# Attention slots: first-group value projection moved to the end of odd slots, with its transpose deferred to the next projection

A Trainium2 kernel in Tile, reviewed for correctness before it was run.

## The reference

~~~python
import math
import jax, jax.numpy as jnp
from jax import lax
import numpy as np
D_MODEL = 1024
BATCH = 1
SEQ = 512
DEPTH = 1
PLE_DIM = 256
D_FF = 2816
C_CONV = D_MODEL
CONV_WIDTH = 31
HEAD_DIM = 128
HEADS_PER_GROUP = 4
GROUPS = ((128, 1), (512, 4), (2048, 16))
N_GROUPS = len(GROUPS)
N_HEADS = HEADS_PER_GROUP * N_GROUPS
ATTN_W = N_HEADS * HEAD_DIM
ATTN_OUT_W = HEADS_PER_GROUP * HEAD_DIM
Q_BLOCK = 128
ROPE_THETA = 10000.0
EPS = 1e-6
NEG = -1e30
IN_SPLITS = (2 * C_CONV, ATTN_W, ATTN_W, ATTN_W, 2 * D_MODEL)
IN_W = sum(IN_SPLITS)
kernel_name = "hybrid_gated_conv_dilated_attn_block"
def rms_norm(x, g):
    xf = x.astype(jnp.float32)
    y = xf * lax.rsqrt(jnp.mean(xf * xf, axis=-1, keepdims=True) + EPS)
    return (y * g.astype(jnp.float32)).astype(x.dtype)
def layer_norm(x, g, b):
    xf = x.astype(jnp.float32)
    mu = jnp.mean(xf, axis=-1, keepdims=True)
    var = jnp.mean(jnp.square(xf - mu), axis=-1, keepdims=True)
    y = (xf - mu) * lax.rsqrt(var + EPS)
    return (y * g.astype(jnp.float32) + b.astype(jnp.float32)).astype(x.dtype)
def swiglu(x, w_gate, w_up, w_down):
    return (jax.nn.silu(x @ w_gate) * (x @ w_up)) @ w_down
def rotary(t, cos, sin):
    t1, t2 = jnp.split(t, 2, axis=-1)
    return jnp.concatenate([t1 * cos - t2 * sin, t2 * cos + t1 * sin], axis=-1).astype(t.dtype)
def dilated_window_attention(q, k, v, dilation, steps):
    b, s, h, hd = q.shape
    L = s // dilation
    nb = -(-L // Q_BLOCK)
    Lp = nb * Q_BLOCK
    def to_strided(t):
        t = t.reshape(b, L, dilation, h, hd).transpose(0, 2, 3, 1, 4)
        t = jnp.pad(t, ((0, 0), (0, 0), (0, 0), (0, Lp - L), (0, 0)))
        return t.reshape(b, dilation, h, nb, Q_BLOCK, hd)
    def with_prev(t):
        prev = jnp.concatenate([jnp.zeros_like(t[:, :, :, :1]), t[:, :, :, :-1]], axis=3)
        return jnp.concatenate([prev, t], axis=4)
    qb = to_strided(q)
    kw = with_prev(to_strided(k))
    vw = with_prev(to_strided(v))
    scores = jnp.einsum('bdhnqc,bdhnkc->bdhnqk', qb, kw).astype(jnp.float32) * (hd ** -0.5)
    qi = jnp.arange(Q_BLOCK)[:, None]
    ki = jnp.arange(2 * Q_BLOCK)[None, :]
    dist = qi + Q_BLOCK - ki
    k_abs = jnp.arange(nb)[:, None, None] * Q_BLOCK - Q_BLOCK + ki[None]
    valid = (dist >= 0)[None] & (dist <= steps)[None] & (k_abs >= 0)
    scores = jnp.where(valid, scores, NEG)
    m = jnp.max(scores, axis=-1, keepdims=True)
    e = jnp.exp(scores - m)
    den = jnp.sum(e, axis=-1)
    o = jnp.einsum('bdhnqk,bdhnkc->bdhnqc', e, vw.astype(jnp.float32)) / den[..., None]
    lse = m[..., 0] + jnp.log(den)
    o = o.reshape(b, dilation, h, Lp, hd)[:, :, :, :L].transpose(0, 3, 1, 2, 4).reshape(b, s, h, hd)
    lse = lse.reshape(b, dilation, h, Lp)[..., :L].transpose(0, 3, 1, 2).reshape(b, s, h)
    return o.astype(q.dtype), lse
def conformer_conv(a_glu, w_dw, b_dw, g_ln, b_ln, w_out):
    a, gate = jnp.split(a_glu, 2, axis=-1)
    a = a * jax.nn.sigmoid(gate)
    a = lax.conv_general_dilated(
        a, w_dw[:, None, :].astype(a.dtype), window_strides=(1,),
        padding=[(CONV_WIDTH - 1, 0)],
        dimension_numbers=('NWC', 'WIO', 'NWC'),
        feature_group_count=C_CONV) + b_dw
    a = jax.nn.silu(layer_norm(a, g_ln, b_ln))
    return a @ w_out
def setup_inputs(seed: int = 0) -> dict:
    key = jax.random.key(seed)
    ks = iter(jax.random.split(key, 32))
    f32 = jnp.float32
    def w(shape, fan_in, scale=1.0):
        return jax.random.normal(next(ks), shape, f32) * (scale * fan_in ** -0.5)
    def gain(shape):
        return 1.0 + 0.02 * jax.random.normal(next(ks), shape, f32)
    def bias(shape):
        return 0.02 * jax.random.normal(next(ks), shape, f32)
    x = jax.random.normal(next(ks), (BATCH, SEQ, D_MODEL), f32)
    p = jax.random.normal(next(ks), (DEPTH, BATCH, SEQ, PLE_DIM), f32)
    positions = jnp.broadcast_to(jnp.arange(SEQ, dtype=jnp.int32)[None], (BATCH, SEQ))
    L = DEPTH
    return {
        "x": x, "p": p, "positions": positions,
        "g_ffn1": gain((L, D_MODEL)),
        "w_ffn1_gate": w((L, D_MODEL, D_FF), D_MODEL),
        "w_ffn1_up": w((L, D_MODEL, D_FF), D_MODEL),
        "w_ffn1_down": w((L, D_FF, D_MODEL), D_FF),
        "g_mix": gain((L, D_MODEL)),
        "w_in": w((L, D_MODEL, IN_W), D_MODEL),
        "w_dw": w((L, CONV_WIDTH, C_CONV), CONV_WIDTH),
        "b_dw": bias((L, C_CONV)),
        "g_conv_ln": gain((L, C_CONV)),
        "b_conv_ln": bias((L, C_CONV)),
        "w_conv_out": w((L, C_CONV, D_MODEL), C_CONV),
        "w_attn_out": w((L, ATTN_OUT_W, D_MODEL), ATTN_OUT_W),
        "w_mix_out": w((L, D_MODEL, D_MODEL), D_MODEL),
        "g_ffn2": gain((L, D_MODEL)),
        "w_ffn2_gate": w((L, D_MODEL, D_FF), D_MODEL),
        "w_ffn2_up": w((L, D_MODEL, D_FF), D_MODEL),
        "w_ffn2_down": w((L, D_FF, D_MODEL), D_FF),
        "g_ple": gain((L, D_MODEL)),
        "w_ple_gate": w((L, D_MODEL, D_MODEL), D_MODEL),
        "w_ple_proj": w((L, PLE_DIM, D_MODEL), PLE_DIM),
        "g_final": gain((D_MODEL,)),
    }
def reference(x, p, positions, g_ffn1, w_ffn1_gate, w_ffn1_up, w_ffn1_down, g_mix, w_in,
              w_dw, b_dw, g_conv_ln, b_conv_ln, w_conv_out, w_attn_out, w_mix_out,
              g_ffn2, w_ffn2_gate, w_ffn2_up, w_ffn2_down, g_ple, w_ple_gate, w_ple_proj,
              g_final):
    b, s, _ = x.shape
    inv_freq = ROPE_THETA ** (-jnp.arange(0, HEAD_DIM, 2, dtype=jnp.float32) / HEAD_DIM)
    ang = positions.astype(jnp.float32)[..., None] * inv_freq
    cos = jnp.cos(ang)[:, :, None, :].astype(x.dtype)
    sin = jnp.sin(ang)[:, :, None, :].astype(x.dtype)
    split_pts = list(np.cumsum(IN_SPLITS)[:-1])
    h = x
    for i in range(DEPTH):
        h = h + 0.5 * swiglu(rms_norm(h, g_ffn1[i]), w_ffn1_gate[i], w_ffn1_up[i], w_ffn1_down[i])
        u = rms_norm(h, g_mix[i])
        z = u @ w_in[i]
        a_glu, q, k, v, gate_logits = jnp.split(z, split_pts, axis=-1)
        y_conv = conformer_conv(a_glu, w_dw[i], b_dw[i], g_conv_ln[i], b_conv_ln[i], w_conv_out[i])
        q = rotary(q.reshape(b, s, N_HEADS, HEAD_DIM), cos, sin)
        k = rotary(k.reshape(b, s, N_HEADS, HEAD_DIM), cos, sin)
        v = v.reshape(b, s, N_HEADS, HEAD_DIM)
        outs, lses = [], []
        for gi, (window, dilation) in enumerate(GROUPS):
            hs = slice(gi * HEADS_PER_GROUP, (gi + 1) * HEADS_PER_GROUP)
            o_g, lse_g = dilated_window_attention(q[:, :, hs], k[:, :, hs], v[:, :, hs],
                                                  dilation, window // dilation)
            outs.append(o_g)
            lses.append(lse_g)
        alpha = jax.nn.softmax(jnp.stack(lses, axis=0), axis=0)
        o = jnp.sum(alpha[..., None].astype(q.dtype) * jnp.stack(outs, axis=0), axis=0)
        y_attn = o.reshape(b, s, ATTN_OUT_W) @ w_attn_out[i]
        g_a, g_b = jnp.split(jax.nn.sigmoid(gate_logits), 2, axis=-1)
        h = h + (g_a * y_conv + g_b * y_attn) @ w_mix_out[i]
        h = h + 0.5 * swiglu(rms_norm(h, g_ffn2[i]), w_ffn2_gate[i], w_ffn2_up[i], w_ffn2_down[i])
        gate = jax.nn.sigmoid(rms_norm(h, g_ple[i]) @ w_ple_gate[i])
        h = h + gate * (p[i] @ w_ple_proj[i])
    return rms_norm(h, g_final)
_drawn_inputs = setup_inputs
def setup_inputs(seed=0):
    import zlib
    import numpy as np
    out = dict(_drawn_inputs(seed))
    spreads = {}
    factors = {'g_ffn1': 6.951,
     'g_mix': 7.745,
     'b_dw': 39.76,
     'g_conv_ln': 190.581,
     'b_conv_ln': 184.285,
     'g_ffn2': 29.745,
     'g_ple': 200.0,
     'g_final': 22.633,
     'w_ple_gate': 17.519,
     'p': 3.375,
     'w_ple_proj': 3.372}
    for name, (base, spread) in spreads.items():
        noise = np.random.default_rng([zlib.crc32(name.encode()), seed]).standard_normal(out[name].shape)
        drawn = base * np.exp(spread * noise) if base else spread * noise
        out[name] = __import__('jax').numpy.asarray(drawn.astype(out[name].dtype))
    for name, factor in factors.items():
        out[name] = (out[name] * factor).astype(out[name].dtype)
    return out
~~~

## The kernel before

This version passed the check below.

Parts that the change does not touch are left out, as marked.

~~~python
import math
from contextlib import ExitStack
import numpy as np
import concourse.bass as bass
import concourse.tile as tile
from concourse import mybir
from concourse._compat import with_exitstack
F32 = mybir.dt.float32
F32R = mybir.dt.float32r
I32 = mybir.dt.int32
AF = mybir.ActivationFunctionType
OP = mybir.AluOpType
AX = mybir.AxisListType
PSUM = bass.MemoryType.PSUM
P = 128
S = 512
D = 1024
DF = 2816
KD = D // P
KF = DF // P
NB = S // P
HD = 128
NSLOT = 4
NG = 3
TAPS = 31
EPS = 1e-6
NEG = -1e30
ISQ = HD ** -0.5
DILATIONS = (1, 4, 16)
V_G1, V_GM, V_G2, V_GP, V_GF, V_BDW, V_GLN, V_BLN = (8 * i for i in range(8))
V_DW = 64
C_M = (0, 256, 768, 1280)
MAGIC = float(0x5F3759DF)
NT = 61
SLAB = 1024
NW = 16
RAW = 4
AHEAD = 2
N_NORM = {"1": ((0, 1, 2), (0, 1, 7)), "2": ((0, 0, 6), (0, 1, 3))}
BEHIND = 1.0
LATE = 2
HOLD = 4
LEAD = {"T4": 5, "B11": 3, "B21": 3}
NEXT = 3
EARLIER = 4
FORMS_ = True
FIRST = True
MORE = 1
SUMS = 2
A11, A12, A21, A22 = range(4)
PRODUCTS = ("B11", "B21", "T2", "T1", "T3", "B22", "T4")
MIXED = ("B11", "T1", "T2", "B22", "T3", "B21", "T4")
EARLY = 2
ROUNDS = ((0, 2), (2, 3), (5, 3), (8, 3))
PLAN = (("gu", 2), ("gu", 3), ("gu", 4), ("gu", 5), ("dn", 1, 0), ("dn", 1, 1), ("gu", 6), ("gu", 7), ("gu", 8),
        ("dn", 2, 0), ("dn", 2, 1), ("gu", 9), ("gu", 10), ("dp", 0), ("dn", 3, 0), ("dn", 3, 1))
BY_ = False
N_FORM = 10
N_LAST = 3
N_FIRST = 7
AFTER_M = {"B11": 0, "T1": 3, "T2": 3, "B22": 2, "T3": 2, "B21": 2, "T4": 2}
AFTER = {"B11": 1, "B21": 1, "T2": 1, "T1": 1, "T3": 2, "B22": 2}
TABLES = {"B21": 1, "T3": 1, "B22": 1, "T1": 1}
TABLES_P = 1
TABLES_D = {"B21": 1, "T3": 1, "B22": 1, "T4": 1}
QUOTA = {"T4": 2, "B11": 3, "B21": 2, "T2": 1, "T1": 3, "T3": 3, "B22": 3}
POOL_MIX = False
POOL_SUMS = False
POOLED = ("win", "v", "ao", "co")
RAISED = ("dp", "v0")
BY_DMA = ("B11", "B21", "T4")
N_GLU = (0, 0) + (6,) * 14
N_QK = ((2, 0, 1),) * 6
N_V0, N_V = 4, 1
N_TURN = 6
N_SOON = 2
N_GATE = 6
N_WARM = 10
def _pieces():
    rest, out = 2.0 * math.pi, []
    for _ in range(4):
        e = math.floor(math.log2(rest)) - 11
        p = math.floor(rest / 2.0 ** e) * 2.0 ** e
        out.append(p)
        rest -= p
    return out
TWO_PI = _pieces()
ROUND = 12582912.0
def chunks(j):
    for at, k in ROUNDS:
        if at <= j < at + k:
            return at + j, at + j + k
def ffn_order(n):
    out = [("gq", n, j, q) for j in range(EARLY) for q in range(4)]
    for step in PLAN:
        if step[0] == "dp":
            out += [("dp", n, step[1], m) for m in range(0, KD, 2)]
        else:
            out += [(n, step, q) for q in PRODUCTS]
    return out
def slab_order():
    out = []
    out += ffn_order("1")
    for c in range(KD):
        out += [("win", 8 + c), ("win", c)]
    for s in range(NSLOT):
        out += [("v0", s)]
        for g in range(NG):
            out += [("win", 16 + 4 * g + s), ("win", 28 + 4 * g + s)]
        out += [("v", s, j) for j in range(0 if s % 2 else 4)]
    out += [("win", 48 + m) for m in range(KD)]
    out += [("win", 40 + m) for m in range(KD)]
    out += [("ao", j) for j in range(4)]
    out += [("co", m) for m in range(KD)]
    out += [("m", ("mx", g), q) for g in range(2) for q in MIXED]
    out += ffn_order("2")
    out += [("pT",), ("pp", 0), ("pp", 1)]
    out += [("pg", m) for m in range(KD)]
    return out
@with_exitstack
def block_kernel(ctx: ExitStack, tc: tile.TileContext, a, out):
    nc = tc.nc
    V, A, PE, G = nc.vector, nc.scalar, nc.tensor, nc.gpsimd
    FORMS = G if FORMS_ else V
    const = ctx.enter_context(tc.tile_pool(name="const", bufs=1))
    act = ctx.enter_context(tc.tile_pool(name="act", bufs=1))
    wts = ctx.enter_context(tc.tile_pool(name="wts", bufs=1))
    small = ctx.enter_context(tc.tile_pool(name="small", bufs=1))
    psum = ctx.enter_context(tc.tile_pool(name="psum", bufs=1, space=PSUM))
    dram = ctx.enter_context(tc.tile_pool(name="dram", bufs=1, space=bass.MemoryType.DRAM))
    ctx.enter_context(tc.manual_schedule())
    count = [0]
    def name(n):
        count[0] += 1
        return f"{n}_{count[0]}"
    def T(n, dt=F32, w=S):
        return act.tile([P, w], dt, name=name(n), tag="t", bufs=NT)
    def by_class(t):
        return t.rearrange("p (i c) -> p c i", c=NB)
    def classes(t):
        return t.rearrange("p (c i) -> p c i", c=NB)
    def by_block(t):
        return t.rearrange("p (c b i) -> p b c i", c=NB, b=NB)
    def blocks(t):
        return t.rearrange("p (b c i) -> p b c i", c=NB, b=NB)
    def bank(n="ps", tag="ps"):
        return psum.tile([P, S], F32, name=name(n), tag=tag, bufs=6 if tag == "ps" else 2)
    def tiny(n, w):
        return small.tile([P, w], F32, name=name(n), tag=f"tiny{w}", bufs=10)
    order = slab_order()
    state = {"load": 0, "sum": 0, "early": 0, "split": 0, "use": 0}
    raws, halves = {}, {}
    def quarter(n, step, q):
        x_, y = divmod(q, 2)
        if step[0] == "gu":
            w = a["w_ffn%s_%s" % (n, ("gate", "up")[x_])]
            return [w[c][:, y * S:(y + 1) * S] for c in chunks(step[1])]
        if step[0] == "mx":
            return [a["w_mix_out"][4 * x_ + 2 * step[1] + i][:, y * S:(y + 1) * S] for i in range(2)]
        at, k = ROUNDS[step[1]]
        at = (2 * at + y * k) * P
        return [a["w_ffn%s_down" % n][4 * x_ + 2 * step[2] + i][:, at:at + k * P] for i in range(2)]
    def source(key):
        kind = key[0]
        if kind == "pT":
            return a["pT"]
        if kind == "pg":
            return a["w_ple_gate"][:, :, key[1] * P:(key[1] + 1) * P].rearrange("m p i -> p m i")
        n = {"win": "w_in", "ao": "w_attn_out", "co": "w_conv_out", "pg": "w_ple_gate",
             "pp": "w_ple_proj"}[kind]
        return a[n][key[1]]
    def sources(key):
        if key[0] == "v0":
            return [(slice(2 * j, 2 * j + 2), slice(0, HD), blocks_of(a["w_v"][key[1], j], 2)[:, :, :HD])
                    for j in range(4)]
# ... lines 176 to 189 left out
    def places(t, srcs):
        for ks, cs, src in srcs:
            yield t[:, cs] if ks is None else blocks_of(t, SLAB // cols(srcs))[:, ks, cs], src
    def cols(srcs):
        return max(c.stop for _, c, _ in srcs)
    def by_dma(key):
        return product(key) in BY_DMA or key[0] in POOLED + RAISED or key[0] == "gq" and key[2] > 0
    def product(key):
        return key[2] if key[0] in ("1", "2", "m") else None
    def W(n, dt=F32):
        return wts.tile([P, SLAB], dt, name=name(n), tag="w", bufs=NW)
    def fetch(srcs, first_=False, hold=False):
# ... lines 202 to 204 left out
        for to, src in places(r, srcs):
            (G if first_ else nc.sync).dma_start(to, src)
        return r if srcs[0][0] is not None else r[:, :cols(srcs)]
    def row_of(srcs):
        at, out = 0, []
# ... lines 210 to 214 left out
    def load_one(hold=False):
        i = state["load"]
        key = order[i]
        q = product(key)
        if key[0] == "gq" or q is None:
            raws[i] = fetch(sources(key), first_=key[0] in POOLED or key[0] == "gq" and by_dma(key), hold=hold)
        elif q == "B11":
            for z in (A21, A22, A11):
                quarters[key[:2], z] = fetch(row_of(quarter(key[0], key[1], z)))
        elif q == (MIXED if key[0] == "m" else PRODUCTS)[1]:
            quarters[key[:2], A12] = fetch(row_of(quarter(key[0], key[1], A12)))
        state["load"] = i + 1
    def sum_one():
        i = state["sum"]
        state["sum"] = i + 1
        q = product(order[i])
        if q is None:
            return
        def z(k, pop=False):
# ... lines 234 to 237 left out
        E = G if POOL_SUMS and k[1][0] == "dn" or POOL_MIX and k[0] == "m" else V
        if q in PRODUCTS[:4] and E is V:
            spend(0, 0.17 + w * 0.001)
        if k[0] == "m" and q != "B11":
            if q == "T1":
                r = mixed.pop((k, 1))
                mixed[k, 2] = W("s2")[:, :w]
                E.tensor_sub(mixed[k, 2], r, z(A11))
            elif q == "T2":
                r = mixed.pop((k, 2))
                mixed[k, 4] = W("s4")[:, :w]
                E.tensor_sub(mixed[k, 4], z(A12), r)
            elif q == "B22":
                r = mixed.pop((k, 4))
                s3 = z(A21, True)
                E.tensor_sub(s3, z(A11, True), s3)
                mixed[k, 3] = s3
            elif q == "T3":
                r = mixed.pop((k, 3))
            elif q == "B21":
                r = z(A12, True)
            else:
# ... lines 260 to 263 left out
        if q == "B11":
# ... lines 265 to 267 left out
            E.tensor_add(mixed[k, 1], z(A21), z(A22))
        elif q == "B21":
            r = z(A12)
            mixed[k, 2] = W("s2")[:, :w]
            E.tensor_sub(mixed[k, 2], mixed[k, 1], z(A11))
        elif q == "T2":
            r = mixed[k, 2]
            s3 = z(A21, True)
            E.tensor_sub(s3, z(A11, True), s3)
            mixed[k, 3] = s3
        elif q == "T1":
            r = mixed.pop((k, 1))
            mixed[k, 4] = W("s4")[:, :w]
            E.tensor_sub(mixed[k, 4], z(A12, True), mixed.pop((k, 2)))
        elif q == "T3":
            r = mixed.pop((k, 3))
        elif q == "B22":
            r = mixed.pop((k, 4))
        else:
# ... lines 287 to 313 left out
    def split_one():
        i = state["split"]
        if i in halves:
            state["split"] = i + 1
            return
        r, q, kind = raws.pop(i), product(order[i]), order[i][0]
        if q is not None:
            w = r.shape[-1]
            h, l = W("wh", F32R)[:, :w], W("wl", F32R)[:, :w]
# ... lines 323 to 325 left out
            halves[i] = h, l
        elif kind == "pg":
            hs, ls, low = [], [], W("wl", F32R)
            for c in range(2):
# ... lines 330 to 336 left out
        else:
# ... lines 338 to 341 left out
            V.tensor_sub(l, r, h.bitcast(F32))
        state["split"] = i + 1
    def ahead(what, one, to):
        while state[what] < min(to, len(order)):
            one()
    def soon_(i, to):
        while state["early"] < min(to + 1, len(order)):
            j = state["early"]
            lead = EARLIER if order[i][0] not in ("1", "2", "m") else NEXT
            if j - i > (LEAD.get(product(order[j]), 9) if product(order[j]) else lead):
                break
            early_one()
    def slab(key):
# ... lines 355 to 357 left out
        more, sums = (1, 1) if key[0] == "gq" else (MORE, SUMS)
        ahead_ = AHEAD + (key[0] == "co" and key[1] >= 3)
        for j in range(i + 1, i + ahead_ + sums + 1):
            ahead("load", load_one, j + 1)
            ahead("sum", sum_one, j + 1)
            soon_(i, j)
            ahead("split", split_one, min(j, i + ahead_) + 1)
        if state["early"] < len(order) and product(order[state["early"]]) == "T4":
            soon_(i, i + LEAD["T4"])
        ahead("load", load_one, i + ahead_ + RAW + 1)
# ... lines 368 to 370 left out
    def mm3(ps, wh, wl, xh, xl, start, stop, part=False):
        PE.matmul(ps, wh, xh, start=start, stop=False, skip_group_check=part)
        PE.matmul(ps, wh, xl, start=False, stop=False, skip_group_check=part)
        PE.matmul(ps, wl, xh, start=False, stop=stop, skip_group_check=part)
    def unit(ps, key, xs, ks=range(KD), beside={}):
        h, l = slab(key)
        for k in ks:
            if k in beside:
                beside[k]()
            c = slice(k * P, (k + 1) * P)
            mm3(ps, h[:, c], l[:, c], xs[k][0], xs[k][1], k == ks[0], k == ks[-1])
    def split(src, n, scale=None, w=S):
        h, l = T(n + "h", F32R), T(n + "l", F32R)
        hh, ll = h[:, :w], l[:, :w]
        if scale is None:
            A.activation(hh, src, AF.Copy)
            V.tensor_sub(ll, src, hh.bitcast(F32))
# ... lines 388 to 391 left out
    gx = const.tile([P, V_DW + KD * S], F32, name="gx")
    gains, res = gx[:, :V_DW], gx[:, V_DW:]
    taps = const.tile([P, KD * TAPS], F32, name="taps")
    ident = const.tile([P, P], F32, name="ident")
    freq = const.tile([P, 1], F32, name="freq")
    one = const.tile([P, P], F32, name="one")
    mean = const.tile([P, P], F32, name="mean")
    one_r = const.tile([P, P], F32R, name="one_r")
    warm = const.tile([P, 1], F32, name="warm")
# ... lines 401 to 403 left out
    A.activation(warm, mean[:, 0:1], AF.Silu)
    p = bank("warm")
    for _ in range(N_WARM):
        PE.matmul(p[:, :P], one, one, start=True, stop=True)
    p = None
    def gain(v, c):
        return gains[:, v + c:v + c + 1]
    def begin(norm):
# ... lines 412 to 428 left out
        for c in range(1, KD):
            nc.sync.dma_start(x[c], a["xT"][c - 1])
            if c in (1, 3):
                piece((c + 1) // 2, nc.sync)
        nc.sync.dma_start(ident, a["eye"])
        state["load"] = state["sum"] = state["early"] = state["split"] = 2
        load_one()
        load_one()
        nc.sync.dma_start(taps, a["taps"])
        nc.sync.dma_start(freq, a["cst"][:, C_M[NG]:C_M[NG] + 1])
        for c in range(KD):
            xs.append(split(x[c], "xs", gain(V_G1, c)))
            if c < 3:
                part(c)
# ... lines 443 to 459 left out
    class Norm:
        def __init__(self):
            self.acc = self.last = None
        def add(self, t):
            sq = T("sq")[:, :t.shape[-1]]
# ... lines 465 to 473 left out
        def by_token(self, diag=True):
# ... lines 475 to 483 left out
            m, y, t = (small.tile([P, NB], F32, name=name(q), tag="nt" + q, bufs=2) for q in "myt")
            V.tensor_scalar(m, p[:, :NB], EPS, None, op0=OP.add)
            rsqrt(m, y, t)
            if diag:
                yh, yl = (small.tile([P, NB], F32R, name=name(q), tag="nt" + q, bufs=2) for q in ("yh", "yl"))
# ... lines 489 to 518 left out
    def form_pair(x1, x2, parts_, tile_=None, first_of=None, by=FORMS):
        second, t = [], {"tile": tile_} if first_of is None else first_of
        def sub(o, half, p_, q_):
            def f():
                if o not in t:
# ... lines 524 to 578 left out
    def quarters_of(p, q, h, l, xs_):
# ... lines 580 to 585 left out
        for i, (o, c, th, tl) in enumerate(at):
            PE.matmul(o, l[:, c], th, start=False, stop=i >= len(at) - 2, skip_group_check=True)
    def add(to, m, half, p, factor, into_=None):
        p = p.rearrange("p (c s) -> p c s", s=256)
        a_, b_ = to[m], to[m + 1]
# ... lines 591 to 601 left out
    BANKS = {"B11": "pa", "B21": "pe", "T2": "pa", "T1": "pd", "T3": "pa", "B22": "pd", "T4": "pa"}
    GOES = {"B11": (0, lo), "B21": (0, lo), "T2": (0, hi), "T1": (4, hi), "T3": (4, hi), "B22": (0, hi), "T4": (4, lo)}
    def ffn(n, xs, norm, resid, after):
# ... lines 605 to 618 left out
        def form():
            j, ts, tile_ = waiting.pop(0)
            pairs[j] = {}
            form_pair(*ts, pairs[j], tile_)
        def plain(us_, beside):
            ps = bank("pg"), bank("pu")
            for k in range(KD):
# ... lines 626 to 683 left out
        R = []
        spent[:] = 0.0, 0.0
        for j in range(EARLY):
# ... lines 687 to 693 left out
            if j == 0:
                R = R[0]
# ... lines 696 to 816 left out
        for key in PLAN:
            if key[0] == "gu":
# ... lines 819 to 823 left out
                if key[1] == KF // 2 - 1:
                    xn.clear()
            elif key[0] == "dp":
                while waiting:
                    form()
                down_plain(key[1])
            else:
                if n == "1" and key[1:] == (2, 0):
                    tables()
                down(*key[1:])
        work(999)
    def into(v, xs, norm, resid):
        seen = []
        def first_(m):
            xs[m] = split(resid[m], "xs", gain(v, m))
        def second(m):
            norm.add(resid[m])
# ... lines 841 to 844 left out
    bg = []
    def background(n):
        for _ in range(min(n, len(bg))):
            bg.pop(0)()
    tabs = {}
    def tables():
        ip = act.tile([P, S], I32, name="ipos", tag="t", bufs=NT)
# ... lines 852 to 893 left out
    h = x
    us, unorm = [None] * KD, Norm()
    ffn("1", xs, norm, h, into(V_GM, us, unorm, h))
    background(len(bg))
    mask = T("mask")
    for at, w, c in ((2 * P, P, P), (3 * P, P, C_M[2] - P)):
# ... lines 900 to 908 left out
    def conv_start(cs, glus):
        accs = []
        for c, g in zip(cs, glus):
            acc = psum.tile([P, S], F32, name=name("acc"), tag="cv", bufs=2)
# ... lines 913 to 916 left out
        for s in range(1, TAPS):
            if s == 3 and cs[0]:
                bg.append(lambda: sum_up((cs[0] - 2, cs[0] - 1)))
            for c, g, acc in zip(cs, glus, accs):
# ... lines 921 to 931 left out
    def sum_up(cs):
        if not summed:
            summed.append(T("csum"))
            V.tensor_add(summed[0], *(conv[c] for c in cs))
# ... lines 936 to 940 left out
    def glu(c, p1, p2, tg, g_, halves_=(0, 1)):
        if 0 in halves_:
            V.tensor_mul(tg, p1, R[0])
            A.activation(tg, tg, AF.Sigmoid)
            background(N_GLU[2 * c])
        if 1 in halves_:
            V.tensor_mul(p2, p2, R[0])
            V.tensor_mul(by_class(g_), classes(p2), classes(tg))
            background(N_GLU[2 * c + 1])
            glus.append(g_)
    for c in range(KD):
        z = c, bank("pb"), bank("pa"), T("gg"), T("glu")
        unit(z[1], ("win", 8 + c), us, range(KD), {KD - 1: lambda: R.append(unorm.on_all())} if c == 1 else {})
        if c:
            if late:
                glu(*late)
                late = None
            glu(*z, (0,))
        unit(z[2], ("win", c), us, beside={} if c else {7: lambda: rcols.append(unorm.by_token())})
        if c:
            glu(*z, (1,))
# ... lines 962 to 972 left out
    def exchange(what, w, by_blk, by_cls):
        for i, (src, dst) in enumerate((by_blk, by_cls)):
            if src is None:
                continue
            t = dram.tile([S, w], F32, name=name(what))
# ... lines 978 to 981 left out
            for c in range(NB):
                z = slice(c * P // NB, (c + 1) * P // NB)
                if i:
                    nc.sync.dma_start(dst[z], blk[c])
                else:
                    nc.sync.dma_start(blk[c], src[z])
            if not i:
                nc.sync.dma_start(dst, cls)
    soon = []
    between = []
    def some(n):
        for _ in range(min(n, len(soon))):
            soon.pop(0)()
    def rotary(p, n, extra, blk, dma, fill=(lambda: None,) * 2):
        sw, t = T("sw"), T("rot")
        V.tensor_mul(t, p, rc)
        A.activation(sw[0:64], p[64:128], AF.Copy)
        A.activation(sw[64:128], p[0:64], AF.Copy)
        some(N_SOON)
        fill[0]()
        while between:
            between.pop(0)()
        background(extra[0])
        V.tensor_mul(sw, sw, rs)
        background(extra[1])
        V.tensor_add(t, t, sw)
        h, l = T(n + "h", F32R), T(n + "l", F32R)
        hh, ll = h, l
        if blk:
            t, hh, ll = by_block(t), blocks(h), blocks(l)
        A.activation(hh, t, AF.Copy)
        some(4)
        fill[1]()
        background(extra[2])
        if dma:
            A.activation(ll, hh.bitcast(F32), AF.Copy, scale=-1.0)
# ... lines 1018 to 1026 left out
    class Attention:
        def __init__(self, q, k):
            self.q, self.k = q, k
            self.sc = W("sc"), W("sc")
            self.own, self.other, self.pt = tiny("own", 4 * NB), tiny("other", 4 * NB), {}
            self.own_, self.other_ = (t.rearrange("p (x e) -> p x e", e=2) for t in (self.own, self.other))
        def place(self, x):
            lo = P if x == 0 else 0
            return self.sc[x // NB][:, x % NB * 2 * P + lo:(x % NB + 1) * 2 * P], lo
        def score(self, xs):
            bank_ = bank("sc")
            ps = [bank_[:, i * 2 * P:(i + 1) * 2 * P] for i in range(2)]
            for x, p in zip(xs, ps):
# ... lines 1040 to 1048 left out
            for x, p in zip(xs, ps):
                t, lo = self.place(x)
                m0 = x // NB * 2 * P
                V.tensor_tensor_reduce(out=t, in0=p[:, lo:], in1=mask[:, m0 + lo:m0 + 2 * P], op0=OP.add, op1=OP.max,
                                       scale=1.0, scalar=-3.0e38, accum_out=self.own_[:, x, 0:1])
        def scores(self, xs):
            return {i + 4: lambda x=x: self.score((x, x + 1)) for i, x in enumerate(xs) if i % 2 == 0}
        def last(self):
            return self.scores(range(NB, 2 * NB))
        def soft(self, xs):
            nm = tiny("nm", NB)
# ... lines 1060 to 1092 left out
        def turn(self, i):
            p, n = bank("pt"), 0
            for j in range(2):
                for z in range(2):
# ... lines 1097 to 1101 left out
                    else:
                        src = self.sc[1][:, (2 * (i - 2) + j) * 2 * P + z * P:][:, :P]
                    PE.transpose(p[:, n * P:(n + 1) * P], src, ident)
                    n += 1
            w = n * P
            pt = W("pt", F32R)
            h, l = pt[:, :w], pt[:, S:S + w]
            A.activation(h, p[:, :w], AF.Copy)
            between.append(lambda: V.tensor_sub(l, p[:, :w], h.bitcast(F32)))
            self.pt[i] = h, l, pt
        def values(self, i):
            ph, pl, pt = self.pt.pop(i)
            if i != 1:
                self.po = bank("po")
            for j in range(2):
                if i < 2:
                    kb = 2 * i + j
                    w = P if kb == NB - 1 else 2 * P
                    vh, vl = self.v0
                    c, z = slice(kb * HD, (kb + 1) * HD), slice(j * 2 * P, j * 2 * P + w)
                    mm3(self.po[:, kb * P:kb * P + w], vh[:, c], vl[:, c], ph[:, z], pl[:, z], kb == 0, kb == NB - 1, True)
                else:
                    for g in range(2):
                        z = slice((2 * j + g) * P, (2 * j + g + 1) * P)
                        vh, vl = (t[:, g * HD:(g + 1) * HD] for t in self.v[2 * (i - 2) + j])
                        PE.matmul(self.po[:, j * P:(j + 1) * P], vl, ph[:, z], start=j == g == 0, stop=False,
                                  skip_group_check=True)
                        PE.matmul(sums(self.po, j), vh, parts(pt, z), start=False, stop=j == g == 1,
                                  skip_group_check=True)
            if i == 1:
                self.first = T("ot")
                A.activation(by_block(self.first), blocks(self.po), AF.Copy)
            if i > 1:
                t, p = self.first[:, (i - 2) * 2 * P:(i - 1) * 2 * P], self.po
                between.append(lambda t=t: V.tensor_add(t, t, p[:, :2 * P]))
                between.append(lambda t=t: V.tensor_add(t, t, p[:, 2 * P:]))
            if i == 3:
                t = self.first
                between.append(lambda: oT.append(split(t, "oT")))
                self.po = self.first = self.v = self.sc = None
        def step(self, n, lag=0):
            if n == 0:
                self.soft(range(NB, 2 * NB))
            for i in {5 + lag: (0, 1), 6 + lag: (2, 3)}.get(n, ()):
                self.values(i)
            for i in {4 + lag: (0, 1), 5 + lag: (2, 3)}.get(n, ()):
                self.turn(i)
        def fill(self, n):
            def nothing():
                pass
            def scale():
                self.weigh(1)
                self.scale(range(NB))
                soon.extend(lambda x=x: self.scale((x,)) for x in range(NB, 2 * NB))
            return {2: (nothing, lambda: self.weigh(0)), 3: (scale, nothing)}.get(n, (nothing,) * 2)
    def values_of(s):
        pv = [bank("pv") for _ in range(NB)]
        for j in range(4):
            wh, wl = (blocks_of(z, 2) for z in slab(("v", s, j)))
            for c in range(NB):
                for kk in range(2):
                    at = 2 * j + kk
                    xh, xl = (classes(z)[:, c] for z in us[at])
                    PE.matmul(pv[c], xh, wh[:, kk], start=at == 0, stop=False)
                    PE.matmul(pv[c], xh, wl[:, kk], start=False, stop=False)
                    PE.matmul(pv[c], xl, wh[:, kk], start=False, stop=at == KD - 1)
                if c % 2:
                    background(2 * N_V)
        vs = [split(pv[c], "v", rcls[:, c:c + 1]) for c in range(NB)]
        background(2)
        return vs
    before = None
    for s in range(NSLOT):
        q, k = [], []
        now = Attention(q, k)
        p = bank("pq")
        unit(p, ("v0", s), us, beside=before.last() if before else {})
        v0 = T("v0")
        V.tensor_mul(blocks(v0), by_block(p), by_block(R))
        p = None
        if before is not None:
            before.step(0)
        some(6)
        background(N_V0)
        def turn0():
            p = bank("pt")
            for b in range(NB):
                PE.transpose(p[:, b * P:(b + 1) * P], v0[:, b * P:(b + 1) * P], ident)
            now.v0 = split(p, "v")
        n = 1
        for g in range(NG):
            for base, dst in ((16, q), (28, k)):
                p = bank("pq")
                unit(p, ("win", base + 4 * g + s), us,
                     beside=now.scores(range(NB)) if n == 4 else {N_TURN: turn0} if n == 1 else {})
                if before is not None:
                    before.step(n)
                if n == 4:
                    now.soft(range(NB))
                dst.append(rotary(p, "qk", N_QK[n - 1], g == 0, g > 0 and base == 16, *([before.fill(n)] if before else [])))
                p = None
                n += 1
        v0 = None
        q = k = None
        if s % 2 == 0:
            values = values_of(s)
        now.v = [(h_[:, s % 2 * 2 * P:][:, :2 * P], l_[:, s % 2 * 2 * P:][:, :2 * P]) for h_, l_ in values]
        before, now = now, None
    sg, cv = {}, []
    ln = Norm()
    lead = {}
    def center(cs):
        for c in cs:
            V.tensor_sub(conv[c], conv[c], lead["mean"])
            ln.add(conv[c])
    def normal(cs):
        for c in cs:
            V.tensor_mul(conv[c], conv[c], lead["R"])
    def swish(cs):
        for c in cs:
            A.activation(conv[c], conv[c], AF.Silu, bias=gain(V_BLN, c), scale=gain(V_GLN, c))
            cv.append(split(conv.pop(c), "cv"))
    def average():
        lead["mean"] = p = bank("pm")
        PE.matmul(p, mean, summed[0], start=True, stop=True)
    def root():
        lead.pop("mean")
        ln.by_token()
    def spread():
        lead["R"] = ln.spread()
    def both(f, p, g, q):
        return lambda: (f(p), g(q))
    def nothing():
        pass
    lns = [nothing, nothing, nothing, average] + [lambda i=i: center((i, i + 1)) for i in range(0, KD, 2)]
    lns += [nothing, nothing, root, nothing, nothing, spread, lambda: normal((0, 1, 2, 3)),
            both(normal, (4, 5), swish, (0, 1)), both(normal, (6, 7), swish, (2, 3)),
            lambda: (lead.clear(), swish((4, 5))), lambda: swish((6, 7))]
    def half():
        if not bg and lns:
            lns.pop(0)()
    def side(n):
        if not bg:
            if lns:
                lns.pop(0)()
        else:
            background(n)
    n = 0
    for base in (48, 40):
        for m in range(KD):
            p = bank("pg")
            unit(p, ("win", base + m), us, beside={4: half} if n else before.last())
            t = T("sg")
            V.tensor_mul(t, p, R)
            A.activation(t, t, AF.Sigmoid)
            sg[base, m] = t
            if n < 10:
                before.step(n, 2)
                some(6)
                for f in before.fill(n - 1):
                    f()
                while between:
                    between.pop(0)()
            n += 1
            side(N_GATE)
    before = values = None
    us.clear()
    background(len(bg))
    for j in range(4):
        wh, wl = slab(("ao", j))
        for i in range(2):
            m = 2 * j + i
            p = bank("pb")
            for kk in range(4):
                c = slice((4 * i + kk) * P, (4 * i + kk + 1) * P)
                mm3(p, wh[:, c], wl[:, c], oT[kk][0], oT[kk][1], kk == 0, kk == 3)
            V.tensor_mul(sg[48, m], sg[48, m], p)
            side(0)
    oT.clear()
    while lns:
        side(0)
    BY = G if BY_ else V
    mixes, begun = [{} for _ in range(4)], []
    for m in range(KD):
        p = bank("py")
        unit(p, ("co", m), cv)
        for _ in range(min(N_FORM if m < KD - 1 else N_LAST, len(later))):
            next_job(later)
        t = sg[40, m]
        V.tensor_mul(t, t, p)
        V.tensor_add(t, t, sg.pop((48, m)))
        if m == KD - 1:
            for _ in range(min(N_FORM - N_LAST, len(later))):
                next_job(later)
        if m < 4:
            begun.append(form_pair(t, None, mixes[m], by=BY))
        else:
            form_pair(sg.pop((40, m - 4)), sg.pop((40, m)), mixes[m - 4], None, begun[m - 4], BY)
    begun = None
    t = None
    cv.clear()
    for _ in range(N_FIRST):
        next_job(later)
    xs, norm = [None] * KD, Norm()
    nxt2 = into(V_G2, xs, norm, h)
    for g in range(2):
        ps = {q: bank(q) for q in ("pa", "pe", "pd")}
        for q in MIXED:
            wh, wl = slab(("m", ("mx", g), q))
            for z in mixes:
                while q not in z:
                    next_job(later)
            p = ps[BANKS[q]]
# ... lines 1315 to 1330 left out
    row, gf = dram.tile([1, D], F32, name="row"), [T("gf") for _ in range(2)]
# ... lines 1332 to 1338 left out
    for j in range(2):
        wh, wl = (z.rearrange("p (i k m) -> p k i m", i=4, k=2) for z in slab(("pp", j)))
        for b in range(NB):
            if j and b == 3:
                r = gnorm.by_token(diag=False)
            p = bank("pp")
            for kk in range(2):
                xh, xl = (by_class(z[:, kk * S:(kk + 1) * S])[:, b] for z in (pTh, pTl))
                PE.matmul(p, xh, wh[:, kk], start=kk == 0, stop=False)
                PE.matmul(p, xl, wh[:, kk], start=False, stop=False)
                PE.matmul(p, xh, wl[:, kk], start=False, stop=kk == 1)
            pp[b, j] = T("pp")
            A.activation(pp[b, j], p, AF.Copy)
# ... lines 1352 to 1355 left out
    def products(units, ks=range(KD)):
        for k in ks:
            for b, j, z, p in units:
                xh, xl = (t[:, b * P:(b + 1) * P] for t in gs[k])
                wh, wl = (t[j][:, z] for t in kept[k])
                p = p[:, :z.stop - z.start]
                PE.matmul(p, xh, wh, start=k == 0, stop=False)
                PE.matmul(p, xl, wh, start=False, stop=False)
                PE.matmul(p, xh, wl, start=False, stop=k == KD - 1)
    def turned(b, j, z):
        p = bank("hT", "cv")
        for i in range(z.start // P, z.stop // P):
            PE.transpose(p[:, i * P - z.start:(i + 1) * P - z.start], h[4 * j + i][:, b * P:(b + 1) * P], ident)
        return p
    def close(b, j, z, p, hT):
        w = z.stop - z.start
        t, u, last = T("gt")[:, :w], T("hg")[:, :w], (b, j, z.stop) == (NB - 1, 1, S)
        A.activation(t, p[:, :w], AF.Sigmoid, scale=r[:, b:b + 1])
        V.tensor_mul(t, t, pp[b, j][:, z])
        V.tensor_add(t, t, hT[:, :w])
        part = tiny("part", 1)
        A.activation(u, t, AF.Square, scale=D ** -0.5, accum_out=part)
        if not last:
            V.tensor_mul(t, t, gf[j][:, z])
        if b in sums:
# ... lines 1381 to 1383 left out
        sums[b] = part
        done.setdefault(b, []).append((t, j * S + z.start, w, gf[j][:, z] if last else None))
    def root(b):
        z, y, t = sums[b], tiny("y", 1), tiny("t", 1)
# ... lines 1388 to 1392 left out
    def put_out(b):
        y = sums.pop(b)
        for i, (t, c, w, gain_) in enumerate(done.pop(b)):
            if gain_ is not None:
                V.scalar_tensor_tensor(t, t, y, gain_, op0=OP.mult, op1=OP.mult)
            elif i % 2:
                V.tensor_scalar(t, t, y, None, op0=OP.mult)
            else:
# ... lines 1401 to 1403 left out
    kept = []
    units = [(0, j, whole, bank("pg")) for j in range(2)]
    hTs = [turned(*u[:3]) for u in units]
    for k in range(KD):
# ... lines 1408 to 1413 left out
    for b in range(1, NB):
        for j in range(2):
            for z in (slice(0, 256), slice(256, 512)) if b == NB - 1 and j else (whole,):
                u = b, j, z, bank("pg")
                products([u], range(4))
                hT = turned(*u[:3])
# ... lines 1420 to 1434 left out
def _constants():
    freq = 10000.0 ** (-np.arange(0, HD, 2) / HD)
    return np.concatenate([_masks(), np.tile(freq, 2)[:, None].astype(np.float32)], axis=1)
# ... lines 1438 to 1440 left out
def _layout(i):
# ... lines 1442 to 1451 left out
    f["w_in"] = _cols(np.concatenate([w[:, :5120], w[:, 6656:]], axis=1))
    v = w[:, 5120:6656].reshape(4, 2, P, NG, NSLOT, HD)
    f["w_v"] = np.ascontiguousarray(v.transpose(4, 0, 2, 1, 3, 5).reshape(NSLOT, 4, P, 768))
    f["w_attn_out"] = np.ascontiguousarray(
# ... lines 1456 to 1466 left out
def kernel(**inputs):
# ... lines 1468 to 1471 left out
    aps = {n[3:]: nc.dram_tensor(n, v.shape, mybir.dt.from_np(v.dtype), kind="ExternalInput").ap()
           for n, v in arrays.items()}
    y = nc.dram_tensor("out_y", (S, D), F32, kind="ExternalOutput").ap()
# ... lines 1475 to 1479 left out
~~~

## The change

In odd slots the first-group value projection `("v0", s)` now runs after the six query and key projections, so two slots' value work meets at the slot boundary. The slab order and the program order change together. The transposes of the projected values go into a `pending` dictionary and run beside whichever projection follows, whether in the same slot, the next one or the gate loop. The previous slot's softmax steps shift by one unit in odd slots through `n - odd`.

~~~diff
--- before.py
+++ after.py
@@ -103,11 +103,10 @@
     out += ffn_order("1")
     for c in range(KD):
         out += [("win", 8 + c), ("win", c)]
     for s in range(NSLOT):
-        out += [("v0", s)]
-        for g in range(NG):
-            out += [("win", 16 + 4 * g + s), ("win", 28 + 4 * g + s)]
+        qk = [("win", z + 4 * g + s) for g in range(NG) for z in (16, 28)]
+        out += qk + [("v0", s)] if s % 2 else [("v0", s)] + qk
         out += [("v", s, j) for j in range(0 if s % 2 else 4)]
     out += [("win", 48 + m) for m in range(KD)]
     out += [("win", 40 + m) for m in range(KD)]
     out += [("ao", j) for j in range(4)]
@@ -1169,40 +1168,53 @@
                     background(2 * N_V)
         vs = [split(pv[c], "v", rcls[:, c:c + 1]) for c in range(NB)]
         background(2)
         return vs
-    before = None
+    before, pending = None, {}
     for s in range(NSLOT):
         q, k = [], []
         now = Attention(q, k)
-        p = bank("pq")
-        unit(p, ("v0", s), us, beside=before.last() if before else {})
-        v0 = T("v0")
-        V.tensor_mul(blocks(v0), by_block(p), by_block(R))
-        p = None
-        if before is not None:
-            before.step(0)
-        some(6)
-        background(N_V0)
-        def turn0():
-            p = bank("pt")
-            for b in range(NB):
-                PE.transpose(p[:, b * P:(b + 1) * P], v0[:, b * P:(b + 1) * P], ident)
-            now.v0 = split(p, "v")
+        odd, turned0 = s % 2, {}
+        def first_group(n):
+            p, v0 = bank("pq"), T("v0")
+            unit(p, ("v0", s), us, beside={**(before.last() if before and not odd else {}), **pending})
+            pending.clear()
+            V.tensor_mul(blocks(v0), by_block(p), by_block(R))
+            p = None
+            if before is not None:
+                before.step(n)
+            some(6)
+            background(N_V0)
+            def turn0(now=now):
+                p = bank("pt")
+                for b in range(NB):
+                    PE.transpose(p[:, b * P:(b + 1) * P], v0[:, b * P:(b + 1) * P], ident)
+                now.v0 = split(p, "v")
+            pending[N_TURN] = turn0
+        if not odd:
+            first_group(0)
         n = 1
         for g in range(NG):
             for base, dst in ((16, q), (28, k)):
                 p = bank("pq")
-                unit(p, ("win", base + 4 * g + s), us,
-                     beside=now.scores(range(NB)) if n == 4 else {N_TURN: turn0} if n == 1 else {})
+                beside = dict(pending)
+                pending.clear()
+                if n == 1 and odd:
+                    beside.update(before.last())
+                elif n == 4:
+                    beside.update(now.scores(range(NB)))
+                unit(p, ("win", base + 4 * g + s), us, beside=beside)
                 if before is not None:
-                    before.step(n)
+                    before.step(n - odd)
                 if n == 4:
                     now.soft(range(NB))
-                dst.append(rotary(p, "qk", N_QK[n - 1], g == 0, g > 0 and base == 16, *([before.fill(n)] if before else [])))
+                dst.append(rotary(p, "qk", N_QK[n - 1], g == 0, g > 0 and base == 16,
+                                  *([before.fill(n - odd)] if before else [])))
                 p = None
                 n += 1
-        v0 = None
+        if odd:
+            first_group(6)
+        beside = None
         q = k = None
         if s % 2 == 0:
             values = values_of(s)
         now.v = [(h_[:, s % 2 * 2 * P:][:, :2 * P], l_[:, s % 2 * 2 * P:][:, :2 * P]) for h_, l_ in values]
@@ -1249,9 +1261,9 @@
     n = 0
     for base in (48, 40):
         for m in range(KD):
             p = bank("pg")
-            unit(p, ("win", base + m), us, beside={4: half} if n else before.last())
+            unit(p, ("win", base + m), us, beside={4: half} if n else {**before.last(), **pending})
             t = T("sg")
             V.tensor_mul(t, p, R)
             A.activation(t, t, AF.Sigmoid)
             sg[base, m] = t
~~~

## The check

The check is the build for the chip, then a run in the instruction-level simulator with its race detector on. The run must end, and the outputs must be finite and agree with the reference within bounds. The ways it can end:

A. it passes
B. a data race: two accesses to the same memory (SBUF, PSUM or DRAM) that nothing orders, a PSUM bank conflict among them
C. a semaphore race: a wait that different increments can meet, or an increment or clear that is not ordered with a wait and can change what the wait sees
D. deadlock or hang: instructions wait on each other for ever, whether the build finds the cycle, the simulator stops, or the run times out
E. NaN or inf turns up in an output or on the way
F. wrong values: finite, but they differ from the reference by more than the check allows
G. a read of memory that was never written or still holds another tile's data, or an access out of bounds
H. the build refuses the kernel: no space, an operand or instruction that the hardware rules do not allow, or a check of the builder such as low-precision accumulation
I. the chip stops the program with an error

## The review, before the run

**Order of slabs.** For odd `s`, `qk + [("v0", s)]` walks g, then (16, 28), as the loop does, and `first_group(6)` follows. Slot 2 then starts with its own `v0`. Safe.

**Shifted steps.** In odd slots `before.step(n - odd)` gives steps 0..5 at n = 1..6, and `first_group(6)` gives step 6. Turns 0 and 1 come at n=5 and their `between` subtractions flush in that rotary, before `values(0)` and `values(1)` at n=6. Turns 2 and 3 flush in the n=6 rotary, before step 6. The adds queued by step 6 wait for the next rotary, or for the gate loop's `while between`. Two `po` banks stay held meanwhile, and six banks cover them plus `pq`, `sc` and `pt`. `fill(n - odd)` shifts consistently. Safe.

**Late binding.** `turn0(now=now)` fixes the slot, and `v0` belongs to the call. `now.v0` is set long before `values(0)`. Safe.

**Keys of `beside`.** `last()` returns `self.scores(range(NB, 2 * NB))`. With keys `i + 4` for even i, that is {4: score(4,5), 6: score(6,7)}. `N_TURN` is 6, so `pending` is {6: turn0}.
- Slot 0: no `before`; `turn0` runs alone at n=1. Safe.
- Slot 1, n=1: `pending` is empty, so `beside.update(before.last())` keeps both scores. Safe.
- Slot 2, `first_group(0)`: `{**before.last(), **pending}` has key 6 twice. The later entry wins, and `score((6, 7))` of slot 1 is never issued.
- Gate loop, n=0: `{**before.last(), **pending}` loses `score((6, 7))` of slot 3 the same way.

The old code put `last()` and `turn0` in different units, so the keys never met.

**Data consequence.** `own_[:, 6, 0]`, `own_[:, 7, 0]` and `sc[1][:, 512:1024]` are never written for slots 1 and 3. `step(0)` still calls `soft(range(NB, 2 * NB))`, and `turn(3)` reads that half of `sc[1]`. The `own` columns are probably fresh memory, hence NaN. The `sc` columns are bytes of an earlier weight tile, which the simulator refuses. If the build succeeds, the run cannot pass.

**Lifetime consequence, which comes earlier.** The code drops names deliberately (`p = None`, `q = k = None`, `self.sc = None`); that a tile's slot returns only when its last reference goes is a guess here.

Twelve q/k tiles of `before` plus twelve of `now` cannot fit beside the rest of `NT = 61`. A rough count:
- `us` takes 16, and R, rc, rs and mask take 4.
- The conv chunks and their sum take about 10.
- Old and new `values` come to 16 at `values_of(2)` if both are counted.
- The two slots' split v0 take 4, and `oT` takes 4.
- q/k of groups 1 and 2 for the current slot take 8.

That is about 62 by this estimate, so the real peak may be close to the limit. On that guess the previous slot's q/k must be dropped early, most naturally in the hidden part of `score` after its final pair. That is the call now lost. On these guesses slot 1's 8 to 12 tiles would then survive until `before, now = now, None`, after slot 2's allocations need them.

A second leak, of references, stands by itself. The gate loop never calls `pending.clear()`. `turn0` therefore keeps a reference to slot 3's raw v0 tile and, through `now=now`, to its whole `Attention` (v0 h/l, `own`, `other`, any undropped q/k) to the end of the function. This survives `before = values = None` and lasts through the mix and the second FFN. On the same guess at least three of 61 slots would be lost in phases that look tuned to fill them. A slot shortage of either kind is a deadlock found at build time, before any value is simulated.

**Others.** No semaphores are written by hand, the matmul flags are unchanged, and shapes and dtypes are as before. No new race appears.

Least trust: the two dictionary merges with `pending`, then the missing clear. The doubt is whether the build stops on slots or the simulator stops on the unwritten scores.

A 2%, B 1%, C 1%, D 46%, E 13%, F 4%, G 31%, H 2%, I 0%

Forecast: D.

## The result

The version read memory that it had not written, or went out of bounds.

~~~text
RuntimeError: Attempt to read data for sbuf tensor own_831_5482 (id: 740) accessed memory that's partially uninitialized
~~~

## The repair

A later version passed the same check. Against the failing version:

~~~diff
--- before.py
+++ after.py
@@ -369,19 +369,20 @@
         return halves.pop(i)
     def mm3(ps, wh, wl, xh, xl, start, stop, part=False):
         PE.matmul(ps, wh, xh, start=start, stop=False, skip_group_check=part)
         PE.matmul(ps, wh, xl, start=False, stop=False, skip_group_check=part)
         PE.matmul(ps, wl, xh, start=False, stop=stop, skip_group_check=part)
     def unit(ps, key, xs, ks=range(KD), beside={}):
         h, l = slab(key)
         for k in ks:
             if k in beside:
-                beside[k]()
+                for f in beside[k] if isinstance(beside[k], list) else (beside[k],):
+                    f()
             c = slice(k * P, (k + 1) * P)
             mm3(ps, h[:, c], l[:, c], xs[k][0], xs[k][1], k == ks[0], k == ks[-1])
     def split(src, n, scale=None, w=S):
         h, l = T(n + "h", F32R), T(n + "l", F32R)
         hh, ll = h[:, :w], l[:, :w]
         if scale is None:
             A.activation(hh, src, AF.Copy)
             V.tensor_sub(ll, src, hh.bitcast(F32))
         else:
@@ -1163,26 +1164,28 @@
                     xh, xl = (classes(z)[:, c] for z in us[at])
                     PE.matmul(pv[c], xh, wh[:, kk], start=at == 0, stop=False)
                     PE.matmul(pv[c], xh, wl[:, kk], start=False, stop=False)
                     PE.matmul(pv[c], xl, wh[:, kk], start=False, stop=at == KD - 1)
                 if c % 2:
                     background(2 * N_V)
         vs = [split(pv[c], "v", rcls[:, c:c + 1]) for c in range(NB)]
         background(2)
         return vs
+    def joined(x_, y):
+        return {k: [f for z in (x_, y) if k in z for f in [z[k]]] for k in {**x_, **y}}
     before, pending = None, {}
     for s in range(NSLOT):
         q, k = [], []
         now = Attention(q, k)
         odd, turned0 = s % 2, {}
         def first_group(n):
             p, v0 = bank("pq"), T("v0")
-            unit(p, ("v0", s), us, beside={**(before.last() if before and not odd else {}), **pending})
+            unit(p, ("v0", s), us, beside=joined(before.last() if before and not odd else {}, pending))
             pending.clear()
             V.tensor_mul(blocks(v0), by_block(p), by_block(R))
             p = None
             if before is not None:
                 before.step(n)
             some(6)
             background(N_V0)
             def turn0(now=now):
                 p = bank("pt")
@@ -1190,25 +1193,21 @@
                     PE.transpose(p[:, b * P:(b + 1) * P], v0[:, b * P:(b + 1) * P], ident)
                 now.v0 = split(p, "v")
             pending[N_TURN] = turn0
         if not odd:
             first_group(0)
         n = 1
         for g in range(NG):
             for base, dst in ((16, q), (28, k)):
                 p = bank("pq")
-                beside = dict(pending)
+                beside = before.last() if n == 1 and odd else now.scores(range(NB)) if n == 4 else {}
+                unit(p, ("win", base + 4 * g + s), us, beside=joined(beside, pending))
                 pending.clear()
-                if n == 1 and odd:
-                    beside.update(before.last())
-                elif n == 4:
-                    beside.update(now.scores(range(NB)))
-                unit(p, ("win", base + 4 * g + s), us, beside=beside)
                 if before is not None:
                     before.step(n - odd)
                 if n == 4:
                     now.soft(range(NB))
                 dst.append(rotary(p, "qk", N_QK[n - 1], g == 0, g > 0 and base == 16,
                                   *([before.fill(n - odd)] if before else [])))
                 p = None
                 n += 1
         if odd:
@@ -1256,19 +1255,19 @@
         if not bg:
             if lns:
                 lns.pop(0)()
         else:
             background(n)
     n = 0
     for base in (48, 40):
         for m in range(KD):
             p = bank("pg")
-            unit(p, ("win", base + m), us, beside={4: half} if n else {**before.last(), **pending})
+            unit(p, ("win", base + m), us, beside={4: half} if n else joined(before.last(), pending))
             t = T("sg")
             V.tensor_mul(t, p, R)
             A.activation(t, t, AF.Sigmoid)
             sg[base, m] = t
             if n < 10:
                 before.step(n, 2)
                 some(6)
                 for f in before.fill(n - 1):
                     f()
~~~

## Which parts matter

Each of these was run through the same check:

- only the part of the repair at lines 378 to 378 (from `beside[k]()`) of the failing version: read memory that it had not written, or went out of bounds, as before
- only the part of the repair at lines 1172 to 1172 (from `before, pending = None, {}`) of the failing version: read memory that it had not written, or went out of bounds, as before
- the repair without its part at lines 1179 to 1179 (from `unit(p, ("v0", s), us, beside={**(before.last() if before and not odd `) of the failing version: read memory that it had not written, or went out of bounds, as before
- the repair without its part at lines 1199 to 1205 (from `beside = dict(pending)`) of the failing version: passed the check
- the repair without its part at lines 1265 to 1265 (from `unit(p, ("win", base + m), us, beside={4: half} if n else {**before.la`) of the failing version: read memory that it had not written, or went out of bounds, as before

## Why

Two dictionary merges throw away a piece of work. `last()` is `self.scores(range(NB, 2 * NB))`, and `scores` files each even position under `i + 4`. With NB = 4 it returns key 4 for `score((4, 5))` and key 6 for `score((6, 7))`. `N_TURN` is also 6, so `pending[N_TURN] = turn0` uses a key that `last()` already holds. In `{**before.last(), **pending}` the later entry wins, so `turn0` replaces `score((6, 7))`.

Both maps are filled at two places.
- **Slot 2:** `first_group(0)` runs with slot 1 as `before`. `pending` still holds the `turn0` that slot 1's `first_group(6)` left.
- **Gate loop, n = 0:** slot 3 is `before`, and `pending` holds slot 3's `turn0`.

At either place the `beside` calls that `unit` makes are `score((4, 5))` and `turn0`, and no others. `score` would have written `self.own_[:, x, 0:1]` for x = 6 and 7, which are columns 12 and 14 of the 16-column `own` tile. It would also have written the second half of `sc[1]`.

Next, `step(0)` calls `self.soft(range(NB, 2 * NB))`, which covers x = 4 to 7. `score` had written its columns for x = 0 to 5 and not those for 6 and 7. That agrees with the tool's "partially uninitialized" on `own_831_5482`. The reading instruction lies in the part of `soft` that is left out. In program order slot 2 meets the fault first, but the message does not name a trip.

The repair has `joined` build a list of every function filed under a key, and `unit` call each entry of a list. `score((6, 7))` then runs first and `turn0` after it at k = 6. This cures the fault: the lost work is issued again, and the check, which compares outputs, passes.

The runs of parts settle which uses matter.
- Without the part at line 1179 the version still fails, so the slot 2 merge is enough by itself.
- Without the part at line 1265 it still fails, so the gate loop merge is enough by itself.
- Without the part at lines 1199 to 1205 it passes. No keys meet there: `pending` is empty at n = 1 of odd slots and at n = 4, and n = 1 of even slots adds nothing to it.
- The change in `unit` alone, or the definition of `joined` alone, changes nothing, because the old merges remain.

By the code, lines 1179 and 1265 need both helpers: `joined` must exist, and its lists cannot be called directly. Leaving out one helper from the full repair was not run.

The shown evidence does not tell whether the read of the unwritten half of `sc[1]` would have been refused next, nor whether the lost call kept q and k tiles alive longer. If it did, the build still found slots.

## On a chip

By the code it would do harm: `soft` and `turn(3)` would take whatever bytes lie in the `own` columns and in the half of `sc[1]` as the maxima and scores for entries 6 and 7 of slots 1 and 3, so the attention output would be wrong. This rests on the code alone; nothing was run on a chip.

## The review in hindsight

The review named the cause exactly: both merges, the shared key 6, the lost `score((6, 7))`, and `soft` reading columns that are never written. It then chose D over G.

The step that went wrong is "Lifetime consequence, which comes earlier." It assumed that the lost call also released q and k, which no printed line states, and added a tile count of "about 62 by this estimate" against 61. An estimate that close decides nothing. The firmer consequence, a write that is certainly missing for entries that `step(0)` passes to `soft`, was ranked below it.

The second argument, that the gate loop never calls `pending.clear()`, describes the code correctly. It does not show a shortage: the repaired version still lacks that clear and passes.

The review also expected the `own` columns to read as NaN and gave E 13%. The tool refused the read as uninitialized instead. With the missing write established from printed lines, G was the better forecast.

## What to carry to other kernels

When deferred work is kept in maps keyed by position, list the keys of every pair of maps that a change newly merges: a `{**a, **b}` silently drops the earlier entry of a shared key, and here both merges whose keys met had to be repaired. Then follow each dropped producer to its first reader. Where that missing write is certain from the code, it deserves more weight than a shortage that rests on an approximate tile count.
